# A change to a kernel

A Trainium2 kernel in raw Bass. Each change is traced through the code before it is run; then its result is given, and at the end why.

## The inputs

From the reference program:

~~~python
D_MODEL = 1024
BATCH = 1
SEQ = 1024
DEPTH = 2
DEC_BATCH = 8
DEC_SEQ = 1
PAST_LEN = 1024
PAGE_SIZE = 128
N_POOL_LAYERS = DEPTH // 2
N_ATTN_LAYERS = DEPTH - N_POOL_LAYERS
POOL_WINDOWS = (2, 4, 8, 16)
POOL_GROUP_W = D_MODEL // len(POOL_WINDOWS)
POOL_HIST = max(POOL_WINDOWS) - 1
D_FF = 2816
CONV_W = 3
ATTN_GROUPS = ((128, 1), (512, 4), (2048, 16))
N_GROUPS = len(ATTN_GROUPS)
HEADS_PER_GROUP = 8
HEAD_DIM = 64
ROT_DIM = HEAD_DIM // 4
ROPE_THETA = 500000.0
ATTN_BLOCK = 128
NORM_EPS = 1e-6
NEG_INF = -1e30
kernel_name = "yoco_pool_dilated_decoder_step"
_drawn_inputs = setup_inputs
def setup_inputs(seed: int = 0) -> dict:
    key = jax.random.key(seed)
    ks = jax.random.split(key, 22)
    f32 = jnp.float32
    def nrm(k, shape, s):
        return jax.random.normal(k, shape, f32) * s
    qkv_w = N_GROUPS * HEADS_PER_GROUP * HEAD_DIM
    out_w = HEADS_PER_GROUP * HEAD_DIM
    kv_shape = lambda win: (DEC_BATCH, min(win, PAST_LEN), 2, HEADS_PER_GROUP, HEAD_DIM)
    return {
        'x_prompt': nrm(ks[0], (BATCH, SEQ, D_MODEL), 1.0),
        'x_sample': nrm(ks[1], (DEC_BATCH, DEC_SEQ, D_MODEL), 1.0),
        'state_pool': nrm(ks[2], (N_POOL_LAYERS, DEC_BATCH, POOL_HIST, D_MODEL), 1.0),
        'state_conv': nrm(ks[3], (DEPTH, DEC_BATCH, CONV_W - 1, 2 * D_FF), 1.0),
        'cache_kv_w128': nrm(ks[4], kv_shape(ATTN_GROUPS[0][0]), 1.0),
        'cache_kv_w512': nrm(ks[5], kv_shape(ATTN_GROUPS[1][0]), 1.0),
        'cache_kv_w2048': nrm(ks[6], kv_shape(ATTN_GROUPS[2][0]), 1.0),
        'g_pool': 1.0 + nrm(ks[7], (N_POOL_LAYERS, D_MODEL), 0.05),
        'w_pool': nrm(ks[8], (N_POOL_LAYERS, len(POOL_WINDOWS), POOL_GROUP_W, POOL_GROUP_W), POOL_GROUP_W ** -0.5),
        'pool_scale': 1.0 + nrm(ks[9], (N_POOL_LAYERS, D_MODEL), 0.05),
        'g_ffn': 1.0 + nrm(ks[10], (DEPTH, D_MODEL), 0.05),
        'w_up': nrm(ks[11], (DEPTH, D_MODEL, 2 * D_FF), D_MODEL ** -0.5),
        'conv_w': nrm(ks[12], (DEPTH, CONV_W, 2 * D_FF), CONV_W ** -0.5),
        'conv_b': nrm(ks[13], (DEPTH, 2 * D_FF), 0.01),
        'w_down': nrm(ks[14], (DEPTH, D_FF, D_MODEL), D_FF ** -0.5),
        'g_kv': 1.0 + nrm(ks[15], (D_MODEL,), 0.05),
        'w_kv': nrm(ks[16], (D_MODEL, 2 * qkv_w), D_MODEL ** -0.5),
        'k_gain': 1.0 + nrm(ks[17], (HEAD_DIM,), 0.05),
        'g_attn': 1.0 + nrm(ks[18], (N_ATTN_LAYERS, D_MODEL), 0.05),
        'w_q': nrm(ks[19], (N_ATTN_LAYERS, D_MODEL, qkv_w), D_MODEL ** -0.5),
        'q_gain': 1.0 + nrm(ks[20], (N_ATTN_LAYERS, HEAD_DIM), 0.05),
        'w_o': nrm(ks[21], (N_ATTN_LAYERS, out_w, D_MODEL), out_w ** -0.5),
    }
def setup_inputs(seed=0):
    import zlib
    import numpy as np
    out = dict(_drawn_inputs(seed))
    spreads = {}
    factors = {'conv_b': 6.611, 'g_attn': 8.0, 'q_gain': 8.0}
    for name, (base, spread) in spreads.items():
        noise = np.random.default_rng([zlib.crc32(name.encode()), seed]).standard_normal(out[name].shape)
        drawn = base * np.exp(spread * noise) if base else spread * noise
        out[name] = jnp.asarray(drawn.astype(out[name].dtype))
    for name, factor in factors.items():
        out[name] = (out[name] * factor).astype(out[name].dtype)
    return out
~~~

## The kernel

This version passes the check below. Parts that the changes do not touch are left out, as marked.

~~~python
from contextlib import ExitStack
import numpy as np
import concourse.bass as bass
import concourse.mybir as mybir
P = 128
D = 1024
T = 1024
NS = 8
N = T + NS
NC = 3
NW = N // NC
HN = N // 2
HB = HN // 2
KH = D // P // 2
KC = D // P
F = 2816
NF = F // P
DW = 384
DEPTH = 2
# ... lines 20 to 25 stand in the diff
HEADS = 8
HD = 64
QW = HEADS * HD
DIL = (1, 4, 16)
HW = QW // 2
OW = QW + 2 * HEADS
SK = 129 + 129 + 65
XS = 32 + NS
EPS = 1e-6
NEG = -1e30
F32 = mybir.dt.float32
F32R = mybir.dt.float32r
# ... lines 38 to 42 left out
def build(nc, a, o):
    with ExitStack() as ctx:
        def sem(name):
            return ctx.enter_context(nc.semaphore(name))
        def sb(name, shape, dt=F32, scope=ctx):
            return scope.enter_context(nc.sbuf_tensor(name, shape, dt))
        ps = ctx.enter_context(nc.psum_tensor("ps", [P, 8, 512], F32))
# ... lines 50 to 58 left out
        w12 = sb("w12", [P, 2, 1024], F32R, rx)
        rx.close()
        sb("over_x", [P, KC, N])
        convh = sb("convh", [P, NF * 2, 32])
        rb = sb("rb", [P, N])
        acc = sb("acc", [P, N])
        sq = sb("sq", [P, 2, 16 + N])
        ident = sb("ident", [P, P])
        ones = sb("ones", [P, P])
        cwT = sb("cwT", [P, DEPTH * 3 * 2 * NF])
        cbT = sb("cbT", [P, DEPTH * 2 * NF])
        gT = sb("gT", [P, 6 * KC])
# ... lines 71 to 78 stand in the diff
        rx = ExitStack()
        stage = sb("stage", [P, 3, 1024], F32, rx)
        rx.close()
        rx = ExitStack()
        sb("over_s", [P, 2, 1024], F32, rx)
        w0a = sb("w0a", [P, 2, 512], F32R, rx)
        rx.close()
        sb("over_stage", [P, 3, 1024])
        r1 = ExitStack()
        xh = sb("xh", [P, KC, N], F32R, r1)
        xl = sb("xl", [P, KC, N], F32R, r1)
        r1.close()
# ... lines 91 to 220 left out
        srow = sq[0:NS, 1, 512:512 + QW]
        selS = samp[:, 0:4]
        sel8 = samp[0:64, 4:12]
        del8 = samp[0:64, 12:20]
        del64 = samp[0:NS, 20:84]
        diag = kc[:, 0, :]
        om1 = rb[:, 0:QW]
        om2 = acc[:, 0:QW]
        onew = rb[0:NS, QW:2 * QW]
        kvs = nc.dram_tensor("kvs", [GROUPS, N, 2, QW], F32, kind="Internal").ap()
        qs = nc.dram_tensor("qs", [GROUPS, N, QW], F32, kind="Internal").ap()
        gs = nc.dram_tensor("gs", [DEPTH, NF, P, N], F32, kind="Internal").ap()
# ... lines 233 to 238 stand in the diff
        x_dma = [sem(f"x_dma{i}") for i in range(4)]
        set0 = sem("set0")
        pro_pe = sem("pro_pe")
        pro_v = sem("pro_v")
        pro_a = sem("pro_a")
        vec = sem("vec")
        ssq = sem("ssq")
        rn = sem("rn")
        rn_a = sem("rn_a")
        scl = sem("scl")
        wp_in, wp_h, wp_l = sem("wp_in"), sem("wp_h"), sem("wp_l")
        tl_p, in_gb = sem("tl_p"), sem("in_gb")
        bd, ds_pe, ds_v, ds_h, ds_l = sem("bd"), sem("ds_pe"), sem("ds_v"), sem("ds_h"), sem("ds_l")
        dif_h, dif_l = sem("dif_h"), sem("dif_l")
        pool_pe, pool_x = sem("pool_pe"), sem("pool_x")
        out_w = sem("out_w")
        tl_out = sem("tl_out")
        split_sq, split_acc = sem("split_sq"), sem("split_acc")
        split_hi, split_lo = sem("split_hi"), sem("split_lo")
        xb_h, xb_l, xb_t, xb_m = (sem("xb_" + n) for n in ("h", "l", "t", "m"))
        x_in = sem("x_in")
        class Split:
            def __init__(self, sq, acc):
                self.sq = sq
# ... lines 263 to 278 stand in the diff
                self.kept = 32 * NF * L
                self.up_in = 32 * NF * L
                self.hi = self.lo = 4 * (NF - 1) * L
                self.s0 = 6 * L
                self.sum = 3 * NF * L
                self.pr = 7 * NF * L
                self.cp = 5 * NF * L
                self.cs = 2 * NF * L
                self.sums = self.ra = L
                self.r = 8 * L
                self.rc = 3 * L
# ... lines 290 to 297 stand in the diff
                self.fin = self.xa = 7 * KH * L
        f_up_in = [sem(f"f_up_in{i}") for i in range(2)]
        f_r, f_ct_pe, f_ct, f_ut, f_silu_ng, f_tap, f_hi, f_lo = (sem("f_" + n) for n in ("r", "ct_pe", "ct", "ut", "silu_ng", "tap", "hi", "lo"))
        f_s0h, f_s0l, f_sum, f_pr, f_cp, f_cs, f_rp, f_rc = (sem("f_" + n) for n in (
            "s0h", "s0l", "sum", "pr", "cp", "cs", "rp", "rc"))
        f_sums, f_ra = sem("f_sums"), sem("f_ra")
        f_a, f_b, f_conv, f_prod, f_kept = (sem("f_" + n) for n in ("a", "b", "conv", "prod", "kept"))
        sums_in = sem("sums_in")
        f_wd_in = [sem(f"f_wd_in{i}") for i in range(4)]
        f_dh, f_dl = sem("f_dh"), sem("f_dl")
        f_dn, f_fin, f_xa = sem("f_dn"), sem("f_fin"), sem("f_xa")
# ... lines 309 to 376 left out
        def high_done(L, b, k):
            return (xb_h, 7 * KH * L + SPLITS[L].index((b, k)) + 1)
        def low_done(L, b, k):
            return (xb_l, 7 * KH * L + SPLITS[L].index((b, k)) + 1)
        def sum_done(L, t, k):
            return (xb_t, 4 * KH * L + SUMS[L].index((t, k)) + 1)
# ... lines 383 to 411 left out
        def act_high(act, L, b, k):
# ... lines 413 to 416 left out
            if b[0] == "T":
# ... lines 418 to 420 left out
            nc.scalar.activation(blocks[b][0][:, k, :], src, ACT.Copy, scale=scale).then_inc(xb_h, 1)
        def act_scaled(act, L, k):
            act.wait_ge(*spilled(L, KH + k))
            act.wait_ge(split_sq, split[2 * L].sq + XORDER[L].index(KH + k) + 1)
            r = half(x[:, KH + k, :], 1)
            nc.scalar.activation(r, r, ACT.Copy, scale=xgain(L, KH + k)).then_inc(xb_m, 1)
# ... lines 427 to 460 left out
        def sp_start(sp):
            sp.dma_start(ident[:, :], a["ident"]).then_inc(in_id, 16)
# ... lines 463 to 482 left out
            for L in range(DEPTH):
                sp.dma_start(o["conv_sample"][L, :, 0, :], a["state_conv"][L, :, 1, :]).then_inc(out_w, 16)
# ... lines 485 to 488 left out
        def pe_start(pe):
            pe.wait_ge(in_id, 16)
            for g in range(16):
# ... lines 492 to 494 left out
                for i in range(4):
                    d = 4 * (g % 2) + i
                    mm = pe.transpose(ps[:, g % 8, i * P:(i + 1) * P], xin[:, g // 2, d * P:(d + 1) * P], ident[:, :])
# ... lines 498 to 500 left out
            for d in range(KC):
                mm = pe.transpose(ps[:, 0, d * NS:(d + 1) * NS], xsin[:, d * P:(d + 1) * P], ident[0:NS, 0:NS])
# ... lines 503 to 505 left out
            pe.transpose(ps[:, 1, 0:48], vC[:, :], ident[0:48, 0:48])
            pe.transpose(ps[:, 1, 48:136], vB[:, :], ident[0:88, 0:88])
            for i in range(3):
                mm = pe.transpose(ps[:, 1, 136 + 88 * i:224 + 88 * i], vA[:, i, :], ident[0:88, 0:88])
            mm.then_inc(pro_pe, 1)
            pe.wait_ge(in_ch, 16)
            for q in range(3):
                pe.wait_ge(*((pro_v, 7) if q == 1 else (pro_a, 6 + q // 2)))
                for i in range(CH * q, min(CH * (q + 1), 2 * NF)):
                    c = i - CH * q
                    mm = pe.transpose(ps[:, 3 + q, 32 * c:32 * c + 32], chin[:, i * P:(i + 1) * P], ident[0:32, 0:32])
                mm.then_inc(pro_pe, 1)
        def pro_copy(g):
# ... lines 519 to 521 left out
            if g == 16:
                return [(x[:, :, T:N], ps[:, 0, 0:KC * NS].rearrange("p (i n) -> p i n", i=KC))]
# ... lines 524 to 543 left out
        def dve_start(v):
# ... lines 545 to 573 left out
            def low(c):
# ... lines 575 to 577 left out
                nc.vector.scalar_tensor_tensor(
                    out=dl[:, c % 4, 0:T].rearrange("p (b n) -> p b n", b=2), in0=ps[:, b:b + 2, :],
                    scalar=gT[:, G_POOL + c:G_POOL + c + 1],
                    in1=dh[:, c % 4, 0:T].bitcast(F32).rearrange("p (b n) -> p b n", b=2), op0=ALU.mult,
                    op1=ALU.subtract).then_inc(dif_l, 1)
            def low_samples(c):
                v.wait_ge(ds_h, c + 1)
                nc.vector.tensor_tensor(dl[:, c % 4, T:N], hsum[:, c, :], dh[:, c % 4, T:N].bitcast(F32),
# ... lines 586 to 636 left out
        def act_start(act):
# ... lines 638 to 640 left out
            def turned(g, s):
                act.wait_ge(pro_pe, g + 1)
                for dst, src in pro_copy(g):
                    nc.scalar.activation(dst, src, ACT.Copy).then_inc(s, 1)
# ... lines 645 to 660 left out
            nc.scalar.activation(wh[:, 1:3, :], stage[:, 1:3, :], ACT.Copy).then_inc(wp_h, 1)
            def high(c):
# ... lines 663 to 665 left out
                nc.scalar.activation(dh[:, c % 4, 0:T].rearrange("p (b n) -> p b n", b=2), ps[:, b:b + 2, :], ACT.Copy,
                                     scale=gT[:, G_POOL + c:G_POOL + c + 1]).then_inc(dif_h, 1)
            def high_samples(c):
                act.wait_ge(ds_v, 2)
                nc.scalar.activation(dh[:, c % 4, T:N], hsum[:, c, :], ACT.Copy).then_inc(ds_h, 1)
# ... lines 671 to 777 left out
        def up_src(L, half_, part, f):
            w = a["w_up"][L].rearrange("(k p) n -> p k n", p=P)
            return w[:, KH * part:KH * part + KH, bass.ds(f * P + half_ * F, P)]
        def paired(L, i):
            return i == 6 or (L == 1 and i in (3, 5))
        def steps_before(L, i):
            return sum(NP - 2 if paired(L, j) else NP - 1 for j in range(i))
        def step_done(S, n):
            i, p = n // NP, n % NP
            if p < NP - 2 or (p == NP - 2 and not paired(S.L, i)):
# ... lines 788 to 809 left out
        AH, AL = slice(0, 512), slice(512, 1024)
# ... lines 811 to 814 left out
        def sp_down(sp, L, S, n):
            i, p = n // NP, n % NP
            name, slot = PRODUCTS[i], slot_of(n)
            w = a["w_down"][L]
            r0, r1_ = slice(p * P, (p + 1) * P), slice((NP + p) * P, (NP + p + 1) * P)
# ... lines 820 to 822 left out
            if name in ("P1", "P3", "P2"):
                xsrc = half(gs[L, p if name == "P1" else NP + p], 0 if name == "P3" else 1)
# ... lines 825 to 832 left out
            if i in (1, 3):
                sp.wait_ge(sums_in, summed(L, max(NP + p + 1, W_ROUND[p] + 3) if i == 1 else NP + p + 5))
# ... lines 835 to 842 left out
        def sp_ffn(sp, L, S, begin, done):
# ... lines 844 to 856 left out
            def keep(f):
                sp.wait_ge(f_prod, f + (S.prod + 1))
                sp.dma_start(gs[L, bass.ds(f, 1)].rearrange("o p n -> p (o n)"), cb[:, :]).then_inc(f_kept, 16)
                sp.wait_ge(f_silu_ng, 2 * f + (S.silu + 2))
                sp.dma_start(gneg[L, bass.ds(f, 1)].rearrange("o p n -> p (o n)"), gn[:, :]).then_inc(f_kept, 16)
# ... lines 862 to 875 left out
            with sp.Fori(1, NF - 2) as f:
# ... lines 877 to 880 left out
            keep(NF - 3)
            sp.wait_ge(f_pr, product_done(S, NF - 1, "P1"))
            for n in range(4):
                sp_down(sp, L, S, n)
            keep(NF - 2)
            for n in range(4, 8):
                sp_down(sp, L, S, n)
            sp_down(sp, L, S, 8)
            keep(NF - 1)
            backs = {NP * i + (4 if i == 1 else 2) + 2 * d: (i, d) for i in range(1, 4) for d in range(KH)}
            for n in range(9, NSTEPS):
# ... lines 892 to 897 stand in the diff
                    for d in range(4):
                        sp.wait_ge(*spilled(L, 4 + d))
                if n in (11, 12):
                    for d in range(2):
                        x_back(0, 2 * (n - 11) + d)
        def act_w0(act, S, part):
            out, src, ready = {"A11": (w0a[:, 0, :], stage[:, 0, AH], (f_up_in[0], S.up_in + 32)),
                               "s31": (w31[:, 0, :], rb[:, 0:1024], (f_sum, sums_of(S, 0, "s31"))),
                               "s2": (wa[:, 0, :], s0[:, :], (f_sum, sums_of(S, 0, "s2"))),
                               "A12": (w0x[:, 0, :], stage[:, 1, AH], (f_up_in[1], S.up_in + 32))}[part]
            act.wait_ge(*ready)
            nc.scalar.activation(out, src, ACT.Copy).then_inc(f_s0h, 1)
# ... lines 910 to 985 left out
        def act_copy_e1(act, S, f):
# ... lines 987 to 989 left out
            nc.scalar.activation(bank2(2), bank2(0), ACT.Copy).then_inc(f_cp, 1)
        def act_copy_u2(act, S, f):
# ... lines 992 to 994 left out
            nc.scalar.activation(cols2(half(acc, 0)), bank2(2), ACT.Copy).then_inc(f_cp, 1)
        def act_copy_c11(act, S, f):
            act.wait_ge(f_pr, product_done(S, f, "P2"))
            nc.scalar.activation(cols2(ua[:, 2:2 + HN]), bank2(0), ACT.Copy).then_inc(f_cp, 1)
        def act_copy_u3(act, S, f):
            act.wait_ge(f_pr, product_done(S, f, "P7"))
            nc.scalar.activation(cols2(half(acc, 1)), bank2(2), ACT.Copy).then_inc(f_cp, 1)
        def act_copy_c21(act, S, f):
# ... lines 1003 to 1005 left out
            nc.scalar.activation(cols2(ub[:, 2:2 + HN]), bank2(2), ACT.Copy, scale=-1.0).then_inc(f_cp, 1)
        def act_high_w(act, out, src, ready):
            act.wait_ge(*ready)
            nc.scalar.activation(out, src, ACT.Copy).then_inc(f_hi, 1)
        def act_blocks(act, S, Sx):
# ... lines 1011 to 1018 left out
            nc.scalar.activation(w0a[:, 0, :], stage[:, 1, AL], ACT.Copy).then_inc(f_s0h, 1)
# ... lines 1020 to 1027 left out
            nc.scalar.activation(w0x[:, 0, :], s0[:, :], ACT.Copy).then_inc(f_s0h, 1)
# ... lines 1029 to 1038 left out
            for i in range(2):
                nc.scalar.activation(rb[:, 512 * i:512 * i + 512], ps[:, 7 - i, :], ACT.Copy).then_inc(f_rc, 1)
# ... lines 1041 to 1044 left out
            nc.scalar.activation(rb[:, T:N], ps[:, 7, 0:NS], ACT.Copy).then_inc(f_rc, 1)
        def pe_product(pe, S, w_hi, w_lo, b, bank, first, pre=None):
            hi, lo = blocks[b]
            parts = []
            for k in range(KH):
                cols = slice(k * P, (k + 1) * P)
                parts += three(w_hi[:, cols], w_lo[:, cols], hi[:, k, :], lo[:, k, :])
# ... lines 1052 to 1058 left out
        def pe_ffn(pe, L, S, Sx, done):
# ... lines 1060 to 1067 left out
            for c in range(2):
                mm = pe.matmul(ps[:, 2 + c, 0:HB], ident[:, :], cwT[:, 0:HB], start=True, stop=True)
# ... lines 1070 to 1095 left out
            for i in range(8):
                mm = pe.matmul(ps[:, 7 - i // 4, i % 4 * P:(i % 4 + 1) * P], rtok[:, i:i + 1].to_broadcast([P, P]), ident[:, :],
# ... lines 1098 to 1108 left out
            pe.matmul(ps[:, 7, 0:NS], rtok[0:NS, 8:9].to_broadcast([NS, P]), ident[0:NS, 0:NS], start=True,
                      stop=True).then_inc(f_rp, 1)
            def body(f, last, tails):
# ... lines 1112 to 1115 left out
                pe.wait_ge(f_cp, copied(S, f, "e1"))
                pe_product(pe, S, w24[:, 0, AH], w24[:, 1, AH], "T2", 2, False)
                pe.wait_ge(f_lo, weights(S, f, "A12"))
                pe_product(pe, S, w12[:, 0, AH], w12[:, 1, AH], "B21", 0, False)
                pe_conv_tails(pe, S, tails[0])
                pe.wait_ge(f_cp, copied(S, f, "u2"))
                pe_product(pe, S, w31[:, 0, AH], w31[:, 1, AH], "T3", 2, False)
                if not last:
                    p1(f + 1)
                pe.wait_ge(f_cs, 2 * f + (S.cs + 1))
                pe_product(pe, S, w24[:, 0, AL], w24[:, 1, AL], "B22", 4, False)
                pe_conv_tails(pe, S, tails[1])
# ... lines 1128 to 1136 stand in the diff
                i, p, slot = n // NP, n % NP, slot_of(n)
                cols = slice(d * P, (d + 1) * P)
                for j, (w, m) in enumerate(three(dwh[slot][:, cols], dwl[slot][:, cols], dxh[slot], dxl[slot])):
                    for c in range(2):
                        mm = pe.matmul(ps[:, 2 * d + c, 0:HB], w, m[:, c * HB:(c + 1) * HB],
                                       start=(i in FRESH and p == 0 and j == 0), stop=(last and j == 2), skip_group_check=True)
                return mm
            def ready(n):
                pe.wait_ge(f_dl, S.dl + 2 * n + 2)
            def free(i, d):
                if i:
                    pe.wait_ge(f_xa, S.xa + KH * (i - 1) + d + 1)
                    if L == 1 and i in (4, 6):
                        result_copied(pe, RESULT_AT[i - 1], d)
                elif d < 2:
                    pe.wait_ge(f_cp, copied(S, NF - 1, "C21" if d else "C11"))
# ... lines 1153 to 1159 stand in the diff
                for d in range(KH):
                    if p == 0:
                        free(i, d)
                    mm = one(n, d, p == NP - 1)
                    if p == NP - 1:
                        mm.then_inc(f_fin, 1)
                if p < NP - 1:
                    mm.then_inc(f_dn, 1)
            def last_two(i):
                n = NP * i + NP - 2
                ready(n)
                ready(n + 1)
# ... lines 1172 to 1180 left out
            for d in range(3):
                free(0, d)
                one(0, d, False)
            ready(1)
            for d in range(3):
                one(1, d, False)
            pe_conv_tails(pe, S, TAILS[NF, 0])
            free(0, 3)
            one(0, 3, False).then_inc(f_dn, 1)
            one(1, 3, False).then_inc(f_dn, 1)
            for i in range(7):
                for p in range(2 if i == 0 else 0, NP - 2 if paired(L, i) else NP):
# ... lines 1193 to 1225 stand in the diff
            dve_s31(v, sq[:, 0, 0:1024])
        def dve_w_low31(v, S, f):
            dve_low_w(v, w31[:, 1, :], sq[:, 0, 0:1024], w31[:, 0, :], (f_hi, weights(S, f, "s31")), f_lo)
        def dve_w_s24(v, S, f):
            v.wait_ge(f_sum, sums_of(S, f, "s31"))
            nc.vector.tensor_tensor(sq[:, 1, 0:512], sq[:, 0, 512:1024], stage[:, 0, AH], ALU.add).then_inc(f_sum, 1)
            v.wait_ge(f_sum, sums_of(S, f, "s2"))
            nc.vector.tensor_tensor(sq[:, 1, 512:1024], sq[:, 1, 0:512], stage[:, 1, AH], ALU.add).then_inc(f_sum, 1)
        def dve_c22(v, S, f):
            v.wait_ge(f_cp, copied(S, f, "U3"))
            if not (isinstance(f, int) and f == 0):
                v.wait_ge(f_ut, 2 * f + S.ut)
# ... lines 1238 to 1249 left out
        def dve_tap(v, L, S, f, h, t):
            c, u = (cb, ub) if h else (ca, ua)
            own = 2 * h if t == 1 else 1 + 2 * h
            w = cwT[:, bass.ds(f + ((L * 3 + t) * 2 * NF + h * NF), 1)]
            if t == 1:
                v.wait_ge(f_tap, 2 * f + (S.tap + 1 + h))
            else:
                v.wait_ge(f_conv, 8 * f + (S.conv + own))
            nc.vector.scalar_tensor_tensor(out=c[:, 0:T], in0=u[:, t:t + T], scalar=w, in1=c[:, 0:T],
# ... lines 1259 to 1261 left out
            past = convh[:, bass.ds(f + h * NF, 1), L * 2 * NS + t:(L + 1) * 2 * NS:2].rearrange("p o s -> p (o s)")
            nc.vector.scalar_tensor_tensor(out=c[:, T:N], in0=past, scalar=w, in1=c[:, T:N],
# ... lines 1264 to 1268 left out
        def dve_ffn(v, L, S):
# ... lines 1270 to 1293 left out
            with v.Fori(2, NF - 1) as f:
# ... lines 1295 to 1306 left out
        def dve_down(v, S, n):
            i, slot = n // NP, slot_of(n)
# ... lines 1309 to 1319 left out
        def act_down(act, S, n):
            i, slot = n // NP, slot_of(n)
            act.wait_ge(f_wd_in[n % 4], S.wd_in[n % 4] + 32 * (n // 4) + 32)
            act.wait_ge(*((f_pr, product_done(S, NF - 1, "P5" if n < 4 else "P4")) if n < 8 else step_done(S, n - 4)))
            nc.scalar.activation(dwh[slot], dwr[slot], ACT.Copy).then_inc(f_dh, 1)
            nc.scalar.activation(dxh[slot], dxr[slot], ACT.Copy, scale=-1.0 if i == 1 else 1.0).then_inc(f_dh, 1)
# ... lines 1326 to 1334 left out
        T_LAGS = {0: 2, 1: 1, NP: 2, NP + 1: 1, NP + 4: 1, NP + 5: 1}
        def sums_begun(it):
            return 16 * (sum(n for lag, n in W_LAGS.items() if it - lag in W_ROUND) +
                         sum(n for lag, n in T_LAGS.items() if it - lag in range(NP)))
        def summed(L, it):
            return L * sum(sums_begun(k) for k in range(SUM_ROUNDS)) + sum(sums_begun(k) for k in range(it + 1))
        def pool_sums(q, L, S):
# ... lines 1342 to 1346 left out
            def blocks_of(p):
                return (w[p * P:(p + 1) * P, :], w[(NP + p) * P:(NP + p + 1) * P, :],
                        *(wsum[L, i, p * P:(p + 1) * P, :] for i in range(4)))
            for it in range(SUM_ROUNDS):
# ... lines 1351 to 1358 left out
                for lag in W_LAGS:
                    if it - lag not in W_ROUND:
                        continue
                    a1, a2, s1, s2, s3, s4 = blocks_of(W_ROUND.index(it - lag))
# ... lines 1363 to 1376 left out
                for lag in T_LAGS:
                    p = it - lag
                    if not 0 <= p < NP:
# ... lines 1380 to 1386 left out
                    elif lag == NP:
                        copy(t2, t1)
                        add(t3, half(gs[L, NP + p], 0))
                    elif lag == NP + 1:
                        add(t2, half(gs[L, NP + p], 0))
                    elif lag == NP + 4:
                        copy(t4, t2)
                    else:
                        add(t4, gneg[L, NP + p])
        def act_split_quad(act, S, Sx, i, d):
# ... lines 1397 to 1404 left out
            nc.scalar.activation(quadrant(xh, i, d), quadrant(x, i, d), ACT.Copy).then_inc(split_hi, 1)
# ... lines 1406 to 1421 left out
        def adds_after(S, i):
            return NP * (i + 1) + (1 if paired(S.L, i) else 2)
        def act_downs(act, S):
            for n in range(4, NSTEPS):
# ... lines 1426 to 1435 left out
        def split_quads_at(e, S, n, split_quad):
            for i in (3, 4, 5):
                d = n - NP * (i + 1) - 3
                if 0 <= d < KH:
                    split_quad(e, S, split[1], i, d)
        def dve_downs(v, S):
            for n in range(4, NSTEPS):
                dve_down(v, S, n)
                for i in range(6):
                    if n != adds_after(S, i):
                        continue
                    for d in range(KH):
                        add_x(v, S, i, d)
                        if S.L == 1 and i in RESULT_AT and d == 2:
                            copy_result(v, RESULT_AT[i], 1)
                    if S.L == 1 and i in RESULT_AT:
                        copy_result(v, RESULT_AT[i], 3)
# ... lines 1453 to 1459 stand in the diff
                    act.wait_ge(f_prod, f + S.prod)
                    act.wait_ge(f_kept, 32 * f + S.kept)
# ... lines 1462 to 1469 stand in the diff
            def negated(f, h):
                act.wait_ge(f_prod, f + (S.prod + 1))
                nc.scalar.activation(gn[:, :], half(cb, h), ACT.Copy, scale=-1.0).then_inc(f_silu_ng, 1)
            def body(f, last, tails, h=1):
# ... lines 1474 to 1481 stand in the diff
                act.wait_ge(f_conv, 8 * f + (S.conv - 2))
                act_copy_c11(act, S, f)
                silu(f - 1)
                if last:
                    act_down(act, S, 0)
                act_conv_tails(act, L, S, tails[0])
                act_copy_u3(act, S, f)
                if not last:
                    act_high_w(act, w31[:, 0, :], sq[:, 0, 0:1024], (f_sum, sums_of(S, f + 1, "s31")))
                    negated(f - 1, h)
                    act.wait_ge(f_pr, product_done(S, f, "P3"))
                    act_high_w(act, w24[:, 0, :], sq[:, 1, 0:1024], (f_sum, sums_of(S, f + 1, "s4")))
                else:
                    act_down(act, S, 1)
                    negated(f - 1, 1)
                    act_down(act, S, 2)
                    act_down(act, S, 3)
                act_conv_tails(act, L, S, tails[1])
# ... lines 1500 to 1513 stand in the diff
        RESULTS = ([[(1, (5, 6, 7))]], [[(1, (0, 1, 2, 3))], [(0, (0, 1, 2, 3))]], [[(0, (4, 5, 6, 7))], [(1, (4,))]])
        def result_cols(D1, d):
            return slice((KH * D1 + d) * P, (KH * D1 + d + 1) * P)
        def result_copies(r, d):
            out = []
            for c, parts in enumerate(RESULTS[r]):
                for D1, tiles in parts:
                    out.append((yst[:, tiles[0]:tiles[-1] + 1, result_cols(D1, d)],
                                ps[:, 2 * d + c, 0:len(tiles) * P].rearrange("p (i n) -> p i n", n=P)))
            if r != 1:
                out.append((yst[0:NS, 8, result_cols(1 if r == 0 else 0, d)], ps[0:NS, 2 * d + r // 2, 3 * P:4 * P]))
            return out
        def pe_result(pe, r, d):
            pe.wait_ge(f_xa, ffn[1].xa + KH * (3, 5, 6)[r] + d + 1)
            for c, parts in enumerate(RESULTS[r]):
                for D1, tiles in parts:
                    for k, t in enumerate(tiles):
                        mm = pe.transpose(ps[:, 2 * d + c, k * P:(k + 1) * P], x[:, KH * D1 + d, t * P:(t + 1) * P], ident[:, :])
            if r != 1:
                mm = pe.transpose(ps[0:NS, 2 * d + r // 2, 3 * P:4 * P], x[:, (KH if r == 0 else 0) + d, T:N], ident[:, :])
# ... lines 1534 to 1539 left out
        def copy_result(e, r, d):
            e.wait_ge(wo_y_pe, EARLY + KC + KH * r + d + 1)
            for dst, src in result_copies(r, d):
                if d % 2:
                    nc.vector.tensor_copy(dst, src).then_inc(y_v, 1)
                else:
                    nc.scalar.activation(dst, src, ACT.Copy).then_inc(y_a, 1)
        STORES = sum(2 * (len(p) + (r != 1)) for r, p in enumerate(RESULTS))
        def store_result(e, r, d):
            for i in (d - 1, d):
                result_copied(e, r, i)
            for parts in RESULTS[r]:
                for D1, tiles in parts:
                    cols = slice((KH * D1 + d - 1) * P, (KH * D1 + d + 1) * P)
                    e.dma_start(o["y_prompt"][0][tiles[0] * P:(tiles[-1] + 1) * P, cols].rearrange("(i p) n -> p i n", p=P),
                                yst[:, tiles[0]:tiles[-1] + 1, cols]).then_inc(y_out, 16)
            if r != 1:
                D1 = 1 if r == 0 else 0
                cols = slice((KH * D1 + d - 1) * P, (KH * D1 + d + 1) * P)
                e.dma_start(o["y_sample"][:, 0, cols], yst[0:NS, 8, cols]).then_inc(y_out, 16)
        MT = [P] * 8 + [NS]
        K0 = 5
        def pj_src(u, part, g, later):
# ... lines 1563 to 1566 left out
            return w[later:][bass.ds(g, 1), :, 2 * part:2 * part + 2, :].rearrange("o p k n -> p (o k) n")
        def sp_project(sp):
# ... lines 1569 to 1574 left out
            def body(g, last):
                for u in range(3):
                    for t in range(9):
                        G = 27 * g + 9 * u + t
                        M = MT[t]
# ... lines 1580 to 1585 left out
                        rows = slice(t * P, t * P + M)
                        dst = qs[bass.ds(g, 1), rows, :] if u == 1 else kvs[bass.ds(g, 1), rows, u // 2, :]
                        sp.dma_start(dst.rearrange("o p n -> (o p) n"), kn[0:M, t % 3, :]).then_inc(rows_out[t % 3], 16)
                        if last and u != 1:
                            kept = o["kv_w2048_prompt"][0, rows] if t < 8 else o["kv_w2048_sample"][:, 0]
# ... lines 1591 to 1597 left out
            for m, n in ((1, NSTEPS - 1), (0, NSTEPS), (2, NSTEPS)):
# ... lines 1599 to 1607 left out
            with sp.Fori(0, GROUPS - 1) as g:
# ... lines 1609 to 1615 left out
        def pj_piece(e, g, m, act):
# ... lines 1617 to 1622 left out
            for i in range(2):
# ... lines 1624 to 1632 left out
                if act:
                    ins = nc.scalar.activation(hi, w, ACT.Copy, scale=sc_)
# ... lines 1635 to 1642 left out
        def act_project(act):
# ... lines 1644 to 1647 left out
            def sample_low(g, u):
                act.wait_ge(pj_v, 27 * g + 9 * u + K0 + 8)
                nc.scalar.activation(srow, ps[32:XS, 2, :], ACT.Copy).then_inc(pj_k, 1)
            def body(g, last):
                for u in range(3):
                    for t in range(9):
                        for m in pieces_at(u, t, last):
                            pj_piece(act, g, m, True)
                        M, G = MT[t], 27 * g + 9 * u + t
# ... lines 1657 to 1671 left out
            with act.Fori(0, GROUPS - 1) as g:
                body(g, False)
            body(GROUPS - 1, True)
        def dve_project(v):
# ... lines 1676 to 1682 left out
            nc.vector.tensor_copy(xs[:, :, 0:NS], xh[:, :, T:N].bitcast(F32)).then_inc(pj_x, 1)
            v.wait_ge(split_lo, split[1].lo + 4 * KH)
            nc.vector.tensor_copy(xs[:, :, 32:XS], xl[:, :, T:N].bitcast(F32)).then_inc(pj_x, 1)
# ... lines 1686 to 1689 left out
            def body(g, last):
                for u in range(3):
                    for t in range(9):
# ... lines 1693 to 1696 left out
                        M, G = MT[t], 27 * g + 9 * u + t
# ... lines 1698 to 1724 left out
            with v.Fori(0, GROUPS - 1) as g:
                body(g, False)
            body(GROUPS - 1, True)
        def dve_masks(v):
            v.wait_ge(in_mask, 16)
            nc.vector.tensor_copy(identb[:, :], ident[:, :]).then_inc(at_mk, 1)
# ... lines 1731 to 1738 left out
        def pool_project(q):
# ... lines 1740 to 1742 left out
            with q.Fori(0, GROUPS) as g:
# ... lines 1744 to 1762 left out
        def pe_project(pe):
            def body(g, first, last=False):
                for u in range(3):
                    for t in range(9):
# ... lines 1767 to 1769 left out
                        M, G, tok = MT[t], 27 * g + 9 * u + t, slice(t * P, t * P + MT[t])
# ... lines 1771 to 1800 left out
            with pe.Fori(1, GROUPS - 1) as g:
# ... lines 1802 to 1807 left out
        def tile_rows(src, s):
            g, n, r, _ = STEPS[s]
            if g == 0:
                return [(slice(0, P), src[n * P:(n + 1) * P, :])]
            if g == 1:
                return [(slice(0, P), src.rearrange("(m r) c -> r m c", r=4)[r, n * P:(n + 1) * P, :])]
            v = src.rearrange("(u r) c -> r u c", r=16)
            return [(slice(64 * e, 64 * e + 64), v[2 * n + e]) for e in range(2)]
# ... lines 1816 to 1829 left out
        WIN = (128, 512, T)
        KV_PARTS = [(g, r, min(P, N - r), name) for g, name in enumerate(("kv_w128", "kv_w512"))
                    for r in range(T - WIN[g], N, P)]
# ... lines 1833 to 1842 left out
        def sp_attention(sp):
            sp.wait_ge(pj_pe, 27 * GROUPS)
            def load_q(s):
                if s >= 2:
                    sp.wait_ge(at_tp, 2 * s - 3)
                for part, src in tile_rows(qs[STEPS[s][0], 0:T], s):
                    sp.dma_start(qt[part, s % 2, :], src).then_inc(at_q[s % 2], 16)
            def load_kv(s):
                if s >= 5:
                    sp.wait_ge(at_o, 2 * s - 6 if STEPS[s - 4][3] else 2 * s - 8)
                for part, src in tile_rows(kvs[STEPS[s][0], 0:T].rearrange("t c n -> t (c n)"), s):
                    sp.dma_start(kvt[part, s % 5, :], src).then_inc(at_kv[s % 3], 16)
            def load_sample(n):
                s, g = n // 3, n % 3
                if g == 0:
                    if s >= 2:
                        sp.wait_ge(sm_p, n - 3)
                    sp.dma_start(qb[:, s % 2, :, :], qs[:, T + s, :].partition_broadcast(P)).then_inc(sm_q[s % 2], 16)
# ... lines 1861 to 1870 left out
            for g in range(GROUPS):
                sp.dma_start(qn[:, g, :], qs[g, T:N, :]).then_inc(in_new, 16)
                sp.dma_start(stage[0:NS, g, :], kvs[g, T:N].rearrange("t c n -> t (c n)")).then_inc(in_new, 16)
            sp.dma_start(samp[:, :], a["samp"]).then_inc(in_new, 16)
            for s in range(NSTEP + 3):
# ... lines 1876 to 1884 left out
                if 4 <= s < 4 + len(KV_PARTS):
                    g, first, rows, name = KV_PARTS[s - 4]
                    dst = (o[name + "_prompt"][0] if first < T else o[name + "_sample"][:, 0]).rearrange("t c h e -> t c (h e)")
                    at = first - (T - WIN[g]) if first < T else 0
                    sp.dma_start(dst[at:at + rows], kvs[g, first:first + rows]).then_inc(out_w, 16)
# ... lines 1890 to 1920 left out
        def pe_first_turns(pe):
            pe.wait_ge(at_q[0], moved(0, 2))
            for hp in range(4):
                mm = pe.transpose(ps[:, 7, hp * P:(hp + 1) * P], qt0[:, hp * P:(hp + 1) * P], ident[:, :])
            mm.then_inc(at_tp, 1)
            pe.wait_ge(at_kv[0], 16)
            for hp in range(4):
                mm = pe.transpose(ps[:, 6, hp * P:(hp + 1) * P], kvt0[:, hp * P:(hp + 1) * P], ident[:, :])
# ... lines 1929 to 1935 left out
        def pe_attention(pe):
            def turn(tile, s):
                for hp in range(4):
                    mm = pe.transpose(ps[:, 7, hp * P:(hp + 1) * P], tile[:, hp * P:(hp + 1) * P], ident[:, :])
# ... lines 1940 to 1948 left out
            def scores(i):
# ... lines 1950 to 1962 left out
                for pair in range(2):
                    for w, slot in enumerate(slots):
                        for odd in range(2):
                            part = slice(64 * odd, 64 * odd + 64)
# ... lines 1967 to 1972 left out
            def turn_p(i):
# ... lines 1974 to 1977 left out
                for n in range(8 if wide(i) else 4):
                    mm = pe.transpose(ps[:, 4 + n // 4, n % 4 * P:(n % 4 + 1) * P], prob[:, i % 2, n * P:(n + 1) * P],
                                      ident[:, :])
# ... lines 1981 to 2006 left out
            for i in range(NH + 2):
# ... lines 2008 to 2015 left out
                if i == H_SM:
# ... lines 2017 to 2019 left out
                    for g in range(GROUPS):
                        pe.transpose(ps[0:64, 5, g * P:g * P + KEYS[g]], sc[0:KEYS[g], g * 64:(g + 1) * 64],
                                     ident[0:KEYS[g], 0:KEYS[g]])
# ... lines 2023 to 2026 left out
                if i == H_SM + 2:
                    pe.wait_ge(sm_st, 3)
                    for g in range(GROUPS):
                        mm = pe.transpose(ps[0:KEYS[g], 5, g * 64:(g + 1) * 64], sall[:, g * P:g * P + KEYS[g]],
                                          ident[0:64, 0:64])
# ... lines 2032 to 2137 left out
        def act_attention(act):
            for i in range(NH + 2):
# ... lines 2140 to 2151 left out
                if 0 < i <= NH and wide(i - 1):
                    act.wait_ge(at_pt, i)
                    nc.scalar.activation(probT[:, (i - 1) % 2, 512:1024], ps[:, 5, :], ACT.Copy).then_inc(at_pb, 1)
# ... lines 2155 to 2189 left out
        def dve_merge(v):
# ... lines 2191 to 2236 left out
            def samples():
                v.wait_ge(sm_fh, 1)
                nc.vector.tensor_tensor(oTl[:, :, T:N], ps[:, 5, 0:4 * NS].rearrange("p (c s) -> p c s", c=4),
                                        oTh[:, :, T:N].bitcast(F32), ALU.subtract).then_inc(sm_fl, 1)
# ... lines 2241 to 2289 left out
        def act_merge(act):
# ... lines 2291 to 2294 left out
            def hi(t):
                act.wait_ge(mg_pe, t + 1)
                nc.scalar.activation(oTh[:, :, t * P:(t + 1) * P], ps[:, turn_bank(t), :].rearrange("p (c n) -> p c n", c=4),
                                     ACT.Copy).then_inc(mg_h, 1)
            def middle(t):
                act.wait_ge(mg_v, MG * t + 4)
                for h in range(HEADS):
                    row = om[:, t % 4, 1, h * HD:(h + 1) * HD]
                    ins = nc.scalar.activation(row, row, ACT.Copy, scale=ow[:, t % 2, 3, 8 + h:9 + h])
                ins.then_inc(mg_p, 1)
            def samples():
                act.wait_ge(sm_f, 1)
                nc.scalar.activation(oTh[:, :, T:N], ps[:, 5, 0:4 * NS].rearrange("p (c s) -> p c s", c=4),
                                     ACT.Copy).then_inc(sm_fh, 1)
            def split_wo(k):
                act.wait_ge(piece_in[k % 3], 64 * GROUPS + 16 * (k // 3 + 1))
                nc.scalar.activation(woh[:, k, :], stage[:, k % 3, :], ACT.Copy).then_inc(wo_h, 1)
# ... lines 2312 to 2350 left out
        def pe_merge(pe):
# ... lines 2352 to 2363 left out
            def turn(t):
# ... lines 2365 to 2368 left out
                for c in range(4):
                    cols = slice(c * P, (c + 1) * P)
                    out = ps[:, turn_bank(t), cols]
                    pe.matmul(out, ot[:, t % 2, 0, cols], ident[:, :], start=True, stop=False)
                    mm = pe.matmul(out, om[:, t % 4, 1, cols], ident[:, :], start=False, stop=True)
# ... lines 2374 to 2376 left out
            for t in range(8):
# ... lines 2378 to 2382 left out
                if t == 1:
                    pe.wait_ge(sm_st, 14)
                    for c in range(4):
                        cols = slice(c * P, (c + 1) * P)
                        for i, m in enumerate((om1, om2)):
                            out = ps[:, 5, c * NS + 4 * i:c * NS + 4 * i + 4]
                            pe.matmul(out, m[:, cols], selS, start=True, stop=False)
                            mm = pe.matmul(out, onew[:, cols], ident[0:NS, 4 * i:4 * i + 4], start=False, stop=True)
# ... lines 2391 to 2400 left out
        def _(sp):
            sp_start(sp)
            def begin0(e, n):
                if n == 1:
                    sp_pool_tails(e)
                    e.wait_ge(wp_l, 1)
                    e.wait_ge(wp_h, 1)
            sp_ffn(sp, 0, ffn[0], begin0, pool_x)
            sp_project(sp)
            sp_attention(sp)
            sp_merge(sp)
            def begin1(e, n):
                e.wait_ge(wo_h, 4)
                e.wait_ge(wo_l, 4)
# ... lines 2415 to 2422 stand in the diff
            pool_start(g)
            pool_sums(g, 0, ffn[0])
            pool_quads(g, split[1])
            pool_project(g)
            pool_attention(g)
            pool_split(g, split[2])
            pool_sums(g, 1, ffn[1])
        @block.scalar
        def _(act):
            act_start(act)
            act_ffn(act, 0, ffn[0])
# ... lines 2434 to 2481 left out
def constants():
    ident = np.eye(P, dtype=np.float32)
# ... lines 2484 to 2495 left out
    pos = np.minimum(np.arange(T + P), T).astype(np.float32)
# ... lines 2497 to 2517 left out
    return dict(ident=ident, sel=sel, sdiag=sdiag, band=band, rot=rot, masks=masks, samp=samp, diag=diag)
_OUTS = {
    "y_prompt": (1, T, D), "y_sample": (NS, 1, D), "pool_prompt": (1, 1, HIST, D), "pool_sample": (1, NS, HIST, D),
    "conv_prompt": (DEPTH, 1, 2, 2 * F), "conv_sample": (DEPTH, NS, 2, 2 * F),
    "kv_w128_prompt": (1, 128, 2, HEADS, HD), "kv_w128_sample": (NS, 1, 2, HEADS, HD),
    "kv_w512_prompt": (1, 512, 2, HEADS, HD), "kv_w512_sample": (NS, 1, 2, HEADS, HD),
    "kv_w2048_prompt": (1, T, 2, HEADS, HD), "kv_w2048_sample": (NS, 1, 2, HEADS, HD),
}
def kernel(**inputs):
# ... lines 2527 to 2530 left out
    a = {name[3:]: nc.dram_tensor(name, v.shape, mybir.dt.from_np(v.dtype), kind="ExternalInput").ap()
         for name, v in arrays.items()}
    o = {name: nc.dram_tensor("out_" + name, shape, F32, kind="ExternalOutput").ap() for name, shape in _OUTS.items()}
# ... lines 2534 to 2536 left out
~~~

## The check

Each version is built for the chip and then run in the instruction-level simulator with its race detector on. The run must end, and the outputs must be finite and agree with the reference within bounds. A version can fail by a data race, a semaphore race, a deadlock, NaN or inf, wrong values, a read of memory that it has not written, or a refusal by the build. The simulator fills memory that was never written with NaN and refuses most reads of bytes that still belong to an earlier tile. The race detector takes semaphore waits and drains, with what follows from them, as order. Queue order serves between TensorE's matmuls and transposes, except in the row-tile case below; on another engine it does not order a compute instruction's write after an earlier compute instruction's read, whatever the distance. It also counts as data races, when nothing orders them, two engines on one PSUM bank and 32-partition quadrant, reads included; two matmuls from different row tiles of one tiling mode into one bank and quadrant; and two Pool instructions in which different Q7 cores both read or both write the same 16 partitions, the cores being counted from each operand's start partition. A wait on an engine's compute instruction covers its earlier compute instructions. Most reads of SBUF or PSUM bytes last written under another tensor's name are refused, padding included.

## Change 1, to the kernel above

~~~diff
--- before.py
+++ after.py
@@ -20,6 +20,7 @@
 HIST = 15
 TAIL = HIST + NS
 CT = 2 + NS
+NP = NF // 2
 BW = 144
 WINDOWS = (2, 4, 8, 16)
 GROUPS = 3
@@ -71,8 +72,8 @@
         sel = sb("sel", [NS * HIST, 4, NS])
         sdiag = sb("sdiag", [NS, 4, NS])
         hsum = sb("hsum", [P, KC, NS])
-        utail = sb("utail", [P, 2 * NF, CT])
-        ctm = sb("ctm", [CT, 2, 512])
+        utail = sb("utail", [P, 4, CT, NP])
+        ctm = sb("ctm", [CT * NP, 4, P])
         rtok = sb("rtok", [P, 9])
         xs = sb("xs", [P, KC, XS], F32R)
         rtmp = sb("rtmp", [P, 4, 9])
@@ -233,6 +234,7 @@
         gneg = nc.dram_tensor("gneg", [DEPTH, NF, P, HN], F32, kind="Internal").ap()
         tsum = nc.dram_tensor("tsum", [DEPTH, 4, NF // 2, P, HN], F32, kind="Internal").ap()
         wsum = nc.dram_tensor("wsum", [DEPTH, 4, F // 2, 512], F32, kind="Internal").ap()
+        cts = nc.dram_tensor("cts", [DEPTH, 4, CT, NP, P], F32, kind="Internal").ap()
         xsp = nc.dram_tensor("xsp", [KC, P, N], F32, kind="Internal").ap()
         os_ = nc.dram_tensor("os_", [GROUPS, T, OW], F32, kind="Internal").ap()
         in_id, in_ph, in_xs, in_v, in_ch = (sem(n) for n in ("in_id", "in_ph", "in_xs", "in_v", "in_ch"))
@@ -263,16 +265,14 @@
                 self.acc = acc
                 self.hi = self.lo = 0
         PRODUCTS = ("P1", "P6", "P7", "P4", "P5", "P3", "P2")
-        NP = NF // 2
         NSTEPS = 7 * NP
         FRESH = (0, 4, 6)
         TARGETS = ((0, 1), (0, 0), (1, 0), (1, 1), (1, 0), (0, 0), (0, 1))
         QUADS = {3: 0, 4: 1, 5: 2, 6: 3}
         RESULT_AT = {3: 0, 5: 1, 6: 2}
-        ct_out = [sem(f"ct_out{i}") for i in range(2)]
+        ct_out, cv_out = sem("ct_out"), sem("cv_out")
         class Ffn:
             def __init__(self, L):
-                self.ct_out = [32 * 6 * L, 32 * 5 * L]
                 self.L = L
                 self.ab = self.prod = NF * L
                 self.conv = 8 * NF * L
@@ -290,8 +290,7 @@
                 self.ut = 2 * NF * L
                 self.tap = 2 * NF * L
                 self.silu = 2 * NF * L
-                self.ct_pe = NF // 2 * L
-                self.ct = NF // 2 * L
+                self.ct_pe = self.ct = 4 * L
                 self.wd_in = [32 * (c * L) for c in (20, 19, 19, 19)]
                 self.dh = self.dl = 2 * NSTEPS * L
                 self.dn = (7 * (NP - 1) - 1) * L
@@ -892,6 +891,8 @@
                 if n in backs:
                     x_back(*backs[n])
                 sp_down(sp, L, S, n)
+                if n == NSTEPS - 8:
+                    sp_conv_tails(sp, L)
                 if n == 11:
                     sp.wait_ge(f_kept, S.kept + 32 * NF)
                     sp.wait_ge(f_ut, S.ut + 2 * NF)
@@ -1128,9 +1129,9 @@
                 pe.wait_ge(f_cp, copied(S, f, "U3"))
                 pe_product(pe, S, w12[:, 0, AL], w12[:, 1, AL], "T4", 2, False)
             body(1, False, ((), ()))
-            with pe.Fori(2, NF - 3) as f:
+            with pe.Fori(2, NF - 2) as f:
                 body(f, False, ((), ()))
-            for f in range(NF - 3, NF):
+            for f in range(NF - 2, NF):
                 body(f, f == NF - 1, [TAILS.get((f, h), ()) for h in range(2)])
         def pe_down(pe, L, S):
             def one(n, d, last):
@@ -1153,7 +1154,7 @@
                 elif d == 2:
                     pe.wait_ge(f_cs, S.cs + 2 * NF)
                 else:
-                    pe.wait_ge(f_ct, S.ct + NF // 2)
+                    pe.wait_ge(f_ct, S.ct + 4)
             def step(n):
                 i, p = n // NP, n % NP
                 ready(n)
@@ -1193,33 +1194,37 @@
                     step(NP * i + p)
                 if paired(L, i):
                     last_two(i)
-        TAILS = {(NF - 3, 0): (0, 1), (NF - 3, 1): (2, 3), (NF - 2, 0): (6, 7), (NF - 2, 1): (8, 9), (NF - 1, 0): (4,),
-                 (NF, 0): (5, 10)}
+        TAILS = {(NF - 2, 0): (0,), (NF - 2, 1): (2,), (NF, 0): (1, 3)}
         TAIL_ORDER = [q for some in TAILS.values() for q in some]
         def kept_by(q):
-            return max(2 * (i % NF) + i // NF + 1 for i in range(4 * q, 4 * q + 4))
+            return max(2 * (i % NF) + i // NF + 1 for i in range(NP * q, NP * q + NP))
+        def tail_out(q):
+            i = TAIL_ORDER.index(q)
+            return ps[0:CT * NP, 6 + i % 2, 0:P]
         def pe_conv_tails(pe, S, some):
             for q in some:
                 i = TAIL_ORDER.index(q)
                 pe.wait_ge(f_ut, S.ut + kept_by(q))
                 if i >= 2:
                     pe.wait_ge(f_ct, S.ct + i - 1)
-                for j in range(4):
-                    mm = pe.transpose(ps[0:CT, 6 + i % 2, j * P:(j + 1) * P], utail[:, 4 * q + j, :], ident[:, :])
-                mm.then_inc(f_ct_pe, 1)
+                pe.transpose(tail_out(q), utail[:, q, :, :].rearrange("p c j -> p (c j)"), ident[:, :]).then_inc(f_ct_pe, 1)
+        def sp_conv_tails(sp, L):
+            def rows(c0, c1):
+                return cts[L, :, c0:c1].rearrange("q c j n -> c q (j n)")
+            sp.wait_ge(ct_out, 16 * 4 * (L + 1))
+            sp.dma_start(o["conv_prompt"][L, 0].rearrange("c (q n) -> c q n", q=4), rows(0, 2)).then_inc(cv_out, 16)
+            sp.dma_start(o["conv_sample"][L, :, 1, :].rearrange("c (q n) -> c q n", q=4), rows(2, CT)).then_inc(cv_out, 16)
         def act_conv_tails(act, L, S, some):
             for q in some:
                 i = TAIL_ORDER.index(q)
                 act.wait_ge(f_ct_pe, S.ct_pe + i + 1)
-                if i >= 2 or L:
-                    act.wait_ge(ct_out[i % 2], S.ct_out[i % 2] + 32 * (i // 2))
-                nc.scalar.activation(ctm[:, i % 2, :], ps[0:CT, 6 + i % 2, :], ACT.Copy).then_inc(f_ct, 1)
+                if L:
+                    act.wait_ge(ct_out, 16 * 4)
+                nc.scalar.activation(ctm[:, q, :], tail_out(q), ACT.Copy).then_inc(f_ct, 1)
             for q in some:
                 i = TAIL_ORDER.index(q)
                 act.wait_ge(f_ct, S.ct + i + 1)
-                cols = slice(q * 512, (q + 1) * 512)
-                act.dma_start(o["conv_prompt"][L, 0][:, cols], ctm[0:2, i % 2, :]).then_inc(ct_out[i % 2], 16)
-                act.dma_start(o["conv_sample"][L, :, 1, cols], ctm[2:CT, i % 2, :]).then_inc(ct_out[i % 2], 16)
+                act.dma_start(cts[L, q].rearrange("c j n -> (c j) n"), ctm[:, q, :]).then_inc(ct_out, 16)
         def dve_w_s31(v, S, f):
             for i in range(2):
                 v.wait_ge(f_up_in[i], 32 * f + (S.up_in + 32))
@@ -1453,7 +1458,7 @@
                 if S.L == 0:
                     split_quads_at(v, S, n, dve_split_quad)
         def act_ffn(act, L, S):
-            def tap(f, h):
+            def tap(f, h, late):
                 c, u = (cb, ub) if h else (ca, ua)
                 act.wait_ge(f_b if h else f_a, f + (S.ab + 1))
                 if not (isinstance(f, int) and f == 0):
@@ -1462,8 +1467,8 @@
                 nc.scalar.activation(c[:, :], u[:, 2:2 + N], ACT.Identity,
                                      bias=cbT[:, bass.ds(f + (L * 2 * NF + h * NF), 1)],
                                      scale=cwT[:, bass.ds(f + ((L * 3 + 2) * 2 * NF + h * NF), 1)]).then_inc(f_tap, 1)
-                nc.scalar.activation(utail[:, bass.ds(f + h * NF, 1), :].rearrange("p o c -> p (o c)"), u[:, T:2 + N],
-                                     ACT.Copy).then_inc(f_ut, 1)
+                nc.scalar.activation(utail[:, 2 * h + late, :, bass.ds(f - NP * late, 1)].rearrange("p c o -> p (c o)"),
+                                     u[:, T:2 + N], ACT.Copy).then_inc(f_ut, 1)
             def silu(f):
                 act.wait_ge(f_conv, 8 * f + (S.conv + 6))
                 nc.scalar.activation(ca[:, :], ca[:, :], ACT.Silu).then_inc(f_silu_ng, 1)
@@ -1474,8 +1479,8 @@
                 act_copy_c21(act, S, f - 1)
                 act_copy_e1(act, S, f)
                 act_high_w(act, w12[:, 0, :], stage[:, 1, :], (f_up_in[1], 32 * f + (S.up_in + 32)))
-                tap(f - 1, 0)
-                tap(f - 1, 1)
+                tap(f - 1, 0, h)
+                tap(f - 1, 1, h)
                 act_copy_u2(act, S, f)
                 if not last:
                     act_high_w(act, wa[:, 0, :], stage[:, 0, AH], (f_up_in[0], 32 * f + (S.up_in + 64)))
@@ -1500,14 +1505,14 @@
             body(1, False, ((), ()), 0)
             with act.Fori(2, NP + 1) as f:
                 body(f, False, ((), ()), 0)
-            with act.Fori(NP + 1, NF - 3) as f:
+            with act.Fori(NP + 1, NF - 2) as f:
                 body(f, False, ((), ()))
-            for f in range(NF - 3, NF):
+            for f in range(NF - 2, NF):
                 body(f, f == NF - 1, [TAILS.get((f, h), ()) for h in range(2)])
             f = NF - 1
             act_copy_c21(act, S, f)
-            tap(f, 0)
-            tap(f, 1)
+            tap(f, 0, 1)
+            tap(f, 1, 1)
             act_conv_tails(act, L, S, TAILS[NF, 0])
             silu(f)
             negated(f, 1)
@@ -2415,8 +2420,7 @@
             sp_ffn(sp, 1, ffn[1], begin1, wo_x)
             sp.wait_ge(out_w, 16 * (3 + len(KV_PARTS)))
             sp.wait_ge(tl_out, 32)
-            sp.wait_ge(ct_out[0], 32 * 6 * DEPTH)
-            sp.wait_ge(ct_out[1], 32 * 5 * DEPTH)
+            sp.wait_ge(cv_out, 32 * DEPTH)
             sp.wait_ge(y_out, 16 * STORES)
         @block.gpsimd
         def _(g):
~~~

### Trace

1. Hunks in order.
- `NP = 11` moves to module level.
- `utail` goes from [128, 44, 10] to [128, 4, 10, 11]; `ctm` from [10, 2, 512] to [110, 4, 128].
- New DRAM tensor `cts` [2, 4, 10, 11, 128].
- `ct_out` becomes one semaphore, `cv_out` is new, `Ffn.ct_out` goes.
- `ct_pe` and `ct` bases become 4L.
- `sp_ffn` calls `sp_conv_tails` at n = 69.
- The PE `Fori` ends at 20; static bodies are f = 20, 21.
- `free(0, 3)` waits `f_ct >= S.ct + 4`.
- New `TAILS`, `kept_by`, `tail_out` (banks 6 and 7), one transpose per q, `sp_conv_tails`, and `act_conv_tails` storing to `cts`.
- `tap` gains `late` and writes a strided `utail` column.
- The ACT loops shift like PE's; the final taps pass `late = 1`.
- The final wait becomes `cv_out >= 64`.

2. `utail` indices. `body(f)` calls `tap(f - 1, ., h)`, where body's `h` is `late`. `body(1)` and `Fori(2, 12)` pass 0, so tap f runs 0..10 at column f. `Fori(12, 20)`, f = 20, 21 and the final taps give tap f = 11..21 with late 1, column f - 11 = 0..10. Is any cell unwritten? q = 2h + late takes all four values with all 11 columns, and each write fills 10 elements from `u[:, 1024:1034]`, step 11. All 440 elements are written, in bounds.

3. `kept_by`. Tap (f, h) is increment 2f + h + 1 of `f_ut`. q=0: i = 0..10 gives 21. q=1: i = 11..21 gives 43. q=2: i = 22..32, f = 0..10, h = 1 gives 22. q=3 gives 44. These match the writers of step 2. `TAIL_ORDER = [0, 2, 1, 3]`, banks 6, 7, 6, 7.

4. Transposes. The input `utail[:, q]` is a contiguous [128, 110] fp32 SBUF operand, the output `ps[0:110, bank, 0:128]` starts at partition 0 and fits one bank. Output partition c·11 + j holds tail c of chunk j. ACT copies it to `ctm[:, q, :]`, [110, 128]. Shapes agree.

5. Bank reuse. q=0 goes at (20, 0) into bank 6, q=2 at (20, 1) into bank 7, with no `f_ct` wait for i < 2; a later transpose touches the same bank only for i ≥ 2. q=1 (i=2) waits `f_ct >= S.ct + 1`, the copy out of bank 6; q=3 waits `S.ct + 2`, the copy out of bank 7. `free(0, 3)` waits `S.ct + 4` before the down matmuls write banks 6 and 7. ACT reads after `f_ct_pe >= S.ct_pe + i + 1`. The last earlier readers of banks 6 and 7 are the `rb` copies on ACT; PE's wait on `copied(S, f, "e1")` covers them as earlier ACT instructions. Bank order holds.

6. Is there a cycle? PE at (20, 0) needs `f_ut >= 21`, long met. ACT body(20) waits `f_ct_pe` 1 after `act_copy_c11`; PE reaches the transpose after B21, needing e1 and the A12 weights, which precede it. At (20, 1) PE needs P3-side work and `f_cs`, ACT only then proceeds to body(21). At (22, 0) PE needs 43 and 44, from the final taps, which precede `act_conv_tails` on ACT. SP at n = 69 waits `ct_out >= 64(L + 1)`, issued before `act_downs`. No cycle.

7. `ct_out` values. Layer 0 has four DMAs, total 64; layer 1 brings 128. The waits are ACT at 64 (L = 1), SP at 64 and 128. The Trainium skill, "DMA: Bandwidth & Descriptors", says that DMAs sharing a semaphore can fill a count with partial completions, so only full totals are safe. Can a layer-1 increment help reach 64? Every layer-1 store follows ACT's own `act.wait_ge(ct_out, 16 * 4)`. SP's wait for 64 stands in layer 0, and layer 1's loads are issued by SP after it, so the layer-1 increments follow that wait too. The q=1 and q=3 stores fly together, but nothing waits for 48. The waits are unambiguous.

8. `ctm` hazards. Each q owns its own column block, so a layer has no reuse. The store waits `f_ct >= S.ct + i + 1` for its copy. Layer 1's overwrite waits for all 64, so the layer-0 reads are finished. The removed per-slot waits guarded only the two-slot reuse, which is gone.

9. `utail` rewrite in layer 1. Do the taps overtake layer 0's transposes? ACT waited `f_ct_pe >= 4` in layer 0's last `act_conv_tails`, which orders all four reads before later ACT writes. Within a layer, writes to q=1 and q=3 during the reads of q=0 and q=2 hit disjoint 440-byte blocks; the register-indexed writes in `Fori(12, 20)` stay in blocks 1 and 3.

10. `cts` and outputs. `cts[L, q]` as "(c j) n" is [110, 128], matching `ctm`. `rows(0, 2)` gives [2, 4, 1408]: j and n are adjacent and contiguous. The destination column is q·1408 + j·128 + n. With q = 2h + late this is h·2816 + (11·late + j)·128 + n, the old chunk index f + 22h times 128. Rows 0:2 go to `conv_prompt`, rows 2:10 to `conv_sample[L, :, 1]`, as before. The copies are DRAM to DRAM without a cast, like `state_conv` to `conv_sample` row 0, which is a disjoint row. All of `cts[L]` is written before SP reads it at 64(L + 1).

11. `cv_out`: two DMAs per layer, 4 × 16 = 64 = `32 * DEPTH`, waited once at the end.

12. Moved loop bounds. Trip f = 19 now runs with a register f, `last` false and no tails, the same body as trips 12..18. The removed tail waits on PE were `f_ut` and `f_ct` waits at (19, ·), (20, ·) and (21, 0). Did another access lean on them? Trips 2..18 run without them. Body 21 differs through `act_down`, which carries its own `f_wd_in` and `f_pr` waits. The full wait lists of the products are left out.

13. Space. `utail` stays 1760 bytes per partition; `ctm` shrinks from 4096 to 2048. Later tensors shift by 2 KiB; the printed overlays (`stage`, `w0a`, `over_stage`, `xh`) shift together. The allocations in lines 91 to 220 are left out. The semaphore count is unchanged: two removed, two added.

14. Weighing. Indices, counts, banks and layout all close on printed lines. The riskiest new access is SP's read of `cts` behind a semaphore shared by four DMAs, closed by `sp.wait_ge(ct_out, 16 * 4 * (L + 1))`, a full total. Remaining risk lies in the removed PE waits of body 21 and the strided register-indexed write. The version should pass.

Verdict before the run: it passes the check (chance of passing: 82 in 100).

### Result

The version passed the check. It also gave the right result on a Trainium2 chip.

## Why change 1 passed

A near version failed with a data race:

~~~text
PsumBankConflict: PSUM bank conflict (core 0): Activation READ(ps) and the earlier PE WRITE(ps) both use PSUM bank 6, partitions 0-31, and nothing orders them: the earlier instruction is PE instruction #4172 and engine Activation is only synchronized with PE instructions through #4171.
Prior Instruction I-7089 :  PE Matmult wait:S[f_ut]>=44 out=[dt.float32@ps_set+3456:[[4096, 110], [1, 128]]] in=[dt.float32@ident_set:[[128, 128], [1, 128]], dt.float32@utail_set+330:[[440, 128], [1, 110]]] start_tensor_calc=True stop_tensor_calc=True is_transpose=True tile_size=(128, 128) tile_position=(0, 0)  update:S[f_ct_pe]++1
[cut]
~~~

From that version to this one:

~~~diff
--- before.py
+++ after.py
@@ -1201,8 +1201,11 @@
         def tail_out(q):
             i = TAIL_ORDER.index(q)
-            return ps[0:CT * NP, 6, i * P:(i + 1) * P]
+            return ps[0:CT * NP, 6 + i % 2, 0:P]
         def pe_conv_tails(pe, S, some):
             for q in some:
+                i = TAIL_ORDER.index(q)
                 pe.wait_ge(f_ut, S.ut + kept_by(q))
+                if i >= 2:
+                    pe.wait_ge(f_ct, S.ct + i - 1)
                 pe.transpose(tail_out(q), utail[:, q, :, :].rearrange("p c j -> p (c j)"), ident[:, :]).then_inc(f_ct_pe, 1)
         def sp_conv_tails(sp, L):
~~~

The easiest place to break is the PSUM target of the four tail transposes. At `(NF, 0)` PE issues q=1 and q=3 back to back, while ACT copies each one out after `act.wait_ge(f_ct_pe, S.ct_pe + i + 1)`, a wait that covers only its own transpose and earlier ones.

The rule is in the message and in the Trainium skill, "PSUM — Partial Sum Buffer": two engines must not be on one bank and quadrant at once, even at different columns.

The near version put all four in bank 6 at `i * P`. The message names the PE write with `f_ut>=44` from `utail_set+330` (q=3, i=3; 3456 = 6·512 + 3·128). ACT is ordered only through #4171, one PE instruction earlier, so the read is likely the copy of q=1 from columns 256:384.

Here `ps[0:CT * NP, 6 + i % 2, 0:P]` sends q=1 to bank 6 and q=3 to bank 7, so that copy and that transpose use different banks. The alternation reuses each bank, and `pe.wait_ge(f_ct, S.ct + i - 1)` holds q=1 until q=0 is copied out (count 1) and q=3 until q=2 is (count 2). `free(0, 3)` waits `S.ct + 4` before the down matmuls write banks 6 and 7.

The trace in hindsight. Step 5 decided it: banks 6, 7, 6, 7, the `f_ct` waits at 1 and 2, and `S.ct + 4`. Step 14 ranked SP's read of `cts` as riskiest; the near version failed on the bank instead.

Step 13 is right in "two removed, two added": `ct_out0` and `ct_out1` go, `ct_out` and `cv_out` come.

Step 5's order against earlier users of banks 6 and 7, step 6's waits, step 12's product waits and step 13's overlays rested on left-out lines. The pass settles the removed PE waits and the strided `utail` write for the checker; the chip run also gave the right result.

To carry over. When several PE results are packed into PSUM and another engine copies each out as it completes, check for each copy which bank the next PE write uses: different columns of the same bank and quadrant still conflict, so it needs another bank or quadrant, or a wait that orders the two.
